# A change to a kernel

A Trainium2 kernel in Tile for eight cores. Each change is traced through the code before it is run; then its result is given, and at the end why.

## The inputs

From the reference program:

~~~python
D_MODEL = 1024
BATCH = 1
SEQ = 512
DEPTH = 2
HEAD_DIM = 64
N_HEADS_TOTAL = D_MODEL // HEAD_DIM
A_Q_HEADS = N_HEADS_TOTAL // 4
A_KV_HEADS = max(1, A_Q_HEADS // 2)
B_HEADS = (N_HEADS_TOTAL - A_Q_HEADS) // 2
C_HEADS = N_HEADS_TOTAL - A_Q_HEADS - B_HEADS
A_Q_W = A_Q_HEADS * HEAD_DIM
A_KV_W = A_KV_HEADS * HEAD_DIM
B_W = B_HEADS * HEAD_DIM
C_W = C_HEADS * HEAD_DIM
MIX_W = A_Q_W + B_W + C_W
IN_COLS = A_Q_W + 2 * A_KV_W + 3 * B_W + 3 * C_W
GRID_W = 64
AXIAL_THETA = 10000.0
NA_ROWS_MAX = 8
NA_COLS = 16
C_BRANCHES = ((128, 1), (512, 4), (2048, 16))
ROPE_THETA = 500000.0
ROPE_DIMS = HEAD_DIM // 4
Q_BLOCK = 128
N_EXPERTS = 16
EC_CAPACITY = 2
D_FF_EXPERT = 1024
D_PLE = 256
EPS = 1e-6
NEG_INF = -1e30
kernel_name = "hybrid_parallel_heads_ec_moe_encoder"
_drawn_inputs = setup_float32
def setup_float32(seed: int = 0) -> dict:
    key = jax.random.key(0)
    ks = jax.random.split(key, 20)
    f32 = jnp.float32
    nrm = lambda k, shape, sc: jax.random.normal(k, shape, f32) * sc
    gain = lambda k, shape: 1.0 + 0.05 * jax.random.normal(k, shape, f32)
    return {
        "x": nrm(ks[0], (BATCH, SEQ, D_MODEL), 1.0),
        "p": nrm(ks[1], (DEPTH, BATCH, SEQ, D_PLE), 1.0),
        "g_mix": gain(ks[2], (DEPTH, D_MODEL)),
        "w_in": nrm(ks[3], (DEPTH, D_MODEL, IN_COLS), D_MODEL ** -0.5),
        "qk_gain": gain(ks[4], (DEPTH, 3, 2, HEAD_DIM)),
        "na_bias": nrm(ks[5], (DEPTH, B_HEADS, 2 * NA_ROWS_MAX - 1, 2 * NA_COLS - 1), 0.1),
        "g_out": gain(ks[6], (DEPTH, MIX_W)),
        "w_out": nrm(ks[7], (DEPTH, MIX_W, D_MODEL), MIX_W ** -0.5),
        "g_ffn": gain(ks[8], (DEPTH, D_MODEL)),
        "w_router": nrm(ks[9], (DEPTH, D_MODEL, N_EXPERTS), D_MODEL ** -0.5),
        "w_gate": nrm(ks[10], (DEPTH, N_EXPERTS, D_MODEL, D_FF_EXPERT), D_MODEL ** -0.5),
        "w_up": nrm(ks[11], (DEPTH, N_EXPERTS, D_MODEL, D_FF_EXPERT), D_MODEL ** -0.5),
        "w_down": nrm(ks[12], (DEPTH, N_EXPERTS, D_FF_EXPERT, D_MODEL), D_FF_EXPERT ** -0.5),
        "g_ple": gain(ks[13], (DEPTH, D_MODEL)),
        "w_ple_gate": nrm(ks[14], (DEPTH, D_MODEL, D_MODEL), D_MODEL ** -0.5),
        "w_ple_proj": nrm(ks[15], (DEPTH, D_PLE, D_MODEL), D_PLE ** -0.5),
    }
def setup_float32(seed=0):
    import zlib
    import numpy as np
    out = dict(_drawn_inputs(seed))
    spreads = {}
    factors = {'g_ple': 6.114}
    for name, (base, spread) in spreads.items():
        noise = np.random.default_rng([zlib.crc32(name.encode()), seed]).standard_normal(out[name].shape)
        drawn = base * np.exp(spread * noise) if base else spread * noise
        out[name] = __import__('jax').numpy.asarray(drawn.astype(out[name].dtype))
    for name, factor in factors.items():
        out[name] = (out[name] * factor).astype(out[name].dtype)
    return out
def setup_inputs():
    return {k: jnp.asarray(v).astype(jnp.bfloat16) for k, v in setup_float32(0).items()}
~~~

## The kernel

This version passes the check below.

~~~python
import numpy as np
import ml_dtypes
import concourse.bass as bass
import concourse.tile as tile
from concourse import mybir
BF = mybir.dt.bfloat16
F32 = mybir.dt.float32
I32 = mybir.dt.int32
AF = mybir.ActivationFunctionType
OP = mybir.AluOpType
AX = mybir.AxisListType
G8 = [list(range(8))]
NEG = -1e30
EPS = 1e-6
L, T, D, E = 2, 512, 1024, 16
SLOTS = 64
def input_shard_spec():
    ax = ("core_a", "core_b", "hbm")
    return {
        "w_gate": (None, ax, None, None),
        "w_up": (None, ax, None, None),
        "w_down": (None, ax, None, None),
        "p": (None, None, ax, None),
    }
def _tables():
    bf = ml_dtypes.bfloat16
    pos = np.arange(T)
    inv_ax = 10000.0 ** (-np.arange(0, 32, 2, dtype=np.float64) / 32)
    inv_1d = 500000.0 ** (-np.arange(0, 16, 2, dtype=np.float64) / 16)
    cs = np.zeros((3, 128, 2, T), np.float64)
    cs[:, :, 0, :] = 1.0
    perm = np.zeros((3, 128, 128), np.float32)
    for hd in range(2):
        for base, ang in ((0, (pos // 64)[None, :] * inv_ax[:, None]), (32, (pos % 64)[None, :] * inv_ax[:, None])):
            lo = hd * 64 + base
            for j in range(16):
                cs[0, lo + j, 0] = cs[0, lo + 16 + j, 0] = np.cos(ang[j])
                cs[0, lo + j, 1] = -np.sin(ang[j])
                cs[0, lo + 16 + j, 1] = np.sin(ang[j])
                perm[0, lo + 16 + j, lo + j] = 1.0
                perm[0, lo + j, lo + 16 + j] = 1.0
        ang = pos[None, :] * inv_1d[:, None]
        lo = hd * 64
        for j in range(8):
            cs[2, lo + j, 0] = cs[2, lo + 8 + j, 0] = np.cos(ang[j])
            cs[2, lo + j, 1] = -np.sin(ang[j])
            cs[2, lo + 8 + j, 1] = np.sin(ang[j])
            perm[2, lo + 8 + j, lo + j] = 1.0
            perm[2, lo + j, lo + 8 + j] = 1.0
    bt = np.zeros((3, 128, 896), np.float32)
    p = np.arange(128)[:, None]
    u = np.arange(896)[None, :]
    c, c2 = p % 64, u % 64
    cst = np.clip(c - 8, 0, 48)
    bt[1] = np.where((c2 >= cst) & (c2 < cst + 16), 0.0, NEG)
    d = p + 384 - u
    cnt = (np.abs(d) <= 64).astype(int) + ((d % 4 == 0) & (np.abs(d) <= 256)) + (d % 16 == 0)
    bt[2] = np.where(cnt > 0, np.log(np.maximum(cnt, 1)), NEG)
    flag = np.zeros((8, 4, 1), np.float32)
    flag[2:5] = 1.0
    idx = (511 - np.arange(T)).astype(np.int32).reshape(8, 64, 1)
    sel = np.zeros((6, 2, 128), np.float32)
    sel[0:3, 0] = 1
    sel[3:6, 1] = 1
    ones_blk = np.zeros((128, 128), np.float32)
    ones_blk[:64, :64] = 1
    ones_blk[64:, 64:] = 1
    rev = np.zeros((128, 128), np.float32)
    for i in range(128):
        rev[(i // 64) * 64 + 63 - i % 64, i] = 1
    cb = np.stack([np.eye(128), np.ones((128, 128)), ones_blk, rev, np.full((128, 128), 1.5)], axis=1).astype(bf)
    iota = np.broadcast_to(np.arange(64, dtype=np.float32)[None, :], (128, 64))
    cf = np.concatenate([iota, 2 * iota - 511], axis=1).astype(np.float32)
    csp = np.concatenate([cs.reshape(3, 128, 1024), perm], axis=2).astype(bf)
    bthi = bt.astype(bf)
    btlo = (bt - bthi.astype(np.float32)).astype(bf)
    return dict(csp=csp, bt=np.stack([bthi, btlo], axis=2), flag=flag, idx=idx, sel=sel.astype(bf), cb=cb, cf=cf)
def kernel(tc, ins, outs):
    nc = tc.nc
    tb = _tables()
    dr = {k: nc.inline_tensor(v, name="tab_" + k) for k, v in tb.items()}
    pid = nc.partition_id()
    typ = (pid + 1) // 3
    uu = (typ + 1) // 2
    t2 = typ * typ
    q_off = pid * 128 + t2 * 256
    k_off = pid * 64 + uu * pid * 64 + t2 * 192 + typ * 192 + 256
    v_off = pid * 64 + uu * pid * 64 + t2 * 64 + typ * 576 + 384
    k_off1 = k_off + uu * 64
    v_off1 = v_off + uu * 64
    hb = nc.s_assert_within((pid * 2 - 4) * typ * (2 - typ), 0, 4, skip_runtime_bounds_check_because="pid is in 0..7")
    typ = nc.s_assert_within(typ, 0, 2, skip_runtime_bounds_check_because="pid is in 0..7")
    q_off = nc.s_assert_within(q_off, 0, 2048, skip_runtime_bounds_check_because="pid is in 0..7")
    k_off, k_off1, v_off, v_off1 = (nc.s_assert_within(v, 0, 2752, skip_runtime_bounds_check_because="pid is in 0..7") for v in (k_off, k_off1, v_off, v_off1))
    scratch = nc.dram_tensor("rpb_scratch", [4, 640], BF)
    import contextlib
    with contextlib.ExitStack() as st:
        cpool = st.enter_context(tc.tile_pool(name="const", bufs=1))
        wpool = st.enter_context(tc.tile_pool(name="w", bufs=1))
        work = st.enter_context(tc.tile_pool(name="work", bufs=1))
        pp = st.enter_context(tc.tile_pool(name="ps", bufs=8, space=bass.MemoryType.PSUM))
        nc.scalar.preload_act_table_set("natural_log_exp_and_others")
        def ps(shape, dt=F32):
            return pp.tile(shape, dt, name="b", tag="b")
        wz = work.tile([128, T], BF, name="wz", tag="qsq", bufs=2)
        nc.vector.memset(wz[:], 0.0)
        wps = ps([128, T])
        for i in range(18):
            nc.tensor.matmul(wps[:], wz[:, 0:128], wz[:], start=(i == 0), stop=(i == 17))
        x_halves = [work.tile([128, 2, D], BF, name="x_half", tag=f"yrecv{h}") for h in range(2)]
        x_blk = [x_halves[b // 2][:, b % 2, :] for b in range(4)]
        for b in range(4):
            nc.sync.dma_start(out=x_blk[b], in_=ins["x"][0, b * 128:(b + 1) * 128, :])
        zz = cpool.tile([4, 640], BF, name="zz")
        nc.vector.memset(zz[:], 0.0)
        flag = cpool.tile([4, 1], F32, name="flag")
        nc.sync.dma_start(out=flag[:], in_=dr["flag"][bass.ds(pid, 1), :, :].rearrange("o p t -> p (o t)"))
        for l in range(L):
            nc.sync.dma_start(
                out=zz[2 * l:2 * l + 2, 64:64 + 465],
                in_=ins["na_bias"][l, bass.ds(hb, 2), :, :].rearrange("h a b -> h (a b)"))
        cb = cpool.tile([128, 5, 128], BF, name="cb")
        nc.sync.dma_start(out=cb[:], in_=dr["cb"][:, :, :])
        identb, onesb, blkb, revb, onesb15 = (cb[:, i, :] for i in range(5))
        vec = cpool.tile([64, 128], BF, name="vec")
        for i, nm in enumerate(("g_mix", "g_out", "g_ffn", "g_ple")):
            nc.scalar.dma_start(out=vec[i * 16:(i + 1) * 16, :], in_=ins[nm][:, :].rearrange("l (c p) -> (l c) p", p=128))
        vecq = cpool.tile([4, 128], BF, name="vecq")
        for l in range(L):
            for half in range(2):
                nc.gpsimd.dma_start(
                    out=vecq[2 * l:2 + 2 * l, 64 * half:64 * half + 64],
                    in_=ins["qk_gain"][l, bass.ds(typ, 1), :, :].rearrange("o k d -> (o k) d"))
        def load_w3(l, eng):
            t = wpool.tile([128, 8, 3, 128], BF, name=f"w3_{l}", tag="w3")
            wr = ins["w_in"][l].rearrange("(c p) n -> p c n", p=128)
            eng.dma_start(out=t[:, :, 0, :], in_=wr[:, :, bass.ds(q_off, 128)])
            if l == 0:
                nc.vector.tensor_scalar(zz[:], zz[:], flag[:, 0:1], None, OP.mult)
                nc.sync.dma_start(out=scratch[:, :], in_=zz[:])
            eng.dma_start(out=t[:, :, 1, 0:64], in_=wr[:, :, bass.ds(k_off, 64)])
            eng.dma_start(out=t[:, :, 1, 64:128], in_=wr[:, :, bass.ds(k_off1, 64)])
            eng.dma_start(out=t[:, :, 2, 0:64], in_=wr[:, :, bass.ds(v_off, 64)])
            eng.dma_start(out=t[:, :, 2, 64:128], in_=wr[:, :, bass.ds(v_off1, 64)])
            return t
        w3 = [load_w3(0, nc.sync), None]
        csp = cpool.tile([128, 1152], BF, name="csp")
        nc.sync.dma_start(out=csp[:], in_=dr["csp"][bass.ds(typ, 1), :, :].rearrange("o p t -> p (o t)"))
        perm = csp[:, 1024:1152]
        bts, btraw = {}, {}
        def load_bt(l, eng):
            for hd in range(2):
                raw = work.tile([128, 468], BF, name="btraw", tag="btraw", bufs=2)
                for half, row0 in ((0, 1), (1, 0)):
                    base = scratch[2 * l + hd, :]
                    src = bass.AP(tensor=base.tensor, offset=base.offset + 64 + row0 * 31 + 15 - 63,
                                  ap=[[1, 64], [1, 468]])
                    eng.dma_start(out=raw[64 * half:64 * half + 64, :], in_=src)
                btraw[l, hd] = raw
        evs = []
        def make_bt(l):
            for hd in range(2):
                raw = btraw[l, hd]
                bt = cpool.tile([128, 896], F32, name=f"bt{l}{hd}", tag="bt", bufs=2)
                for hf in range(2):
                    rv = ps([128, 448])
                    w0 = raw[:, 217 * hf:217 * hf + 1]
                    win = bass.AP(tensor=w0.tensor, offset=w0.offset, ap=[list(w0.ap[0]), [31, 7], [1, 64]])
                    nc.tensor.matmul(rv[:], revb, win, start=True, stop=False)
                    for k_ in range(2):
                        nc.tensor.matmul(rv[:], identb, btc[:, k_, 448 * hf:448 * hf + 448], start=False, stop=(k_ == 1))
                    evs.append((bt[:, 448 * hf:448 * hf + 448], rv))
                bts[l, hd] = bt
        def evac_bt(behind=None):
            for o_, rv in evs:
                op = nc.scalar.copy(o_, rv[:])
                if behind is not None:
                    after(op, behind)
            evs.clear()
        load_bt(0, nc.sync)
        btc = cpool.tile([128, 2, 896], BF, name="btc")
        nc.sync.dma_start(out=btc[:], in_=dr["bt"][bass.ds(typ, 1), :, :, :].rearrange("o p k t -> p (o k) t"))
        x_own = work.tile([64, D], BF, name="x_own", tag="x_own")
        nc.gpsimd.dma_start(out=x_own[:], in_=ins["x"][0, bass.ds(pid * 64, 64), :])
        idx = cpool.tile([64, 1], I32, name="idx")
        nc.gpsimd.dma_start(out=idx[:], in_=dr["idx"][bass.ds(pid, 1), :, :].rearrange("o p t -> p (o t)"))
        sel = cpool.tile([6, 2, 128], BF, name="sel")
        nc.gpsimd.dma_start(out=sel[:], in_=dr["sel"][:, :, :])
        cf = cpool.tile([128, 128], F32, name="cf")
        nc.gpsimd.dma_start(out=cf[:], in_=dr["cf"][:, :])
        wr_t, p_own = [], []
        for l in range(L):
            t = cpool.tile([128, 8, E], BF, name=f"wr{l}")
            nc.gpsimd.dma_start(out=t[:], in_=ins["w_router"][l].rearrange("(c p) e -> p c e", p=128))
            wr_t.append(t)
            t = cpool.tile([64, 256], BF, name=f"p_own{l}")
            nc.gpsimd.dma_start(out=t[:], in_=ins["p"][l, 0, :, :])
            p_own.append(t)
        wq = []
        def after(later, earlier):
            tc.add_manual_dep(later.ins, earlier.ins.name,
                              mybir.DependencyInfo(mybir.DependencyClass.Sync, mybir.DependencyReason.DATA),
                              reason="order of the loads")
        def wdma(out, in_):
            d = nc.sync.dma_start(out=out, in_=in_)
            depth = 4 if len(wq) < 56 else 3
            if len(wq) >= depth:
                after(d, wq[-depth])
            wq.append(d)
        def load_big(src):
            t = wpool.tile([128, 8, D], BF, name="wbig", tag="wbig", bufs=7)
            r = src.rearrange("(c p) n -> p c n", p=128)
            for c in range(8):
                wdma(t[:, c, :], r[:, c, :])
            return t
        W = []
        for l in range(L):
            w = {}
            w["out"] = load_big(ins["w_out"][l])
            for e in range(2):
                w["g", e] = load_big(ins["w_gate"][l, e])
                w["u", e] = load_big(ins["w_up"][l, e])
            for e in range(2):
                w["d", e] = wpool.tile([128, 8, D], BF, name="wbig", tag="wbig", bufs=7)
            for nb in range(2):
                for f in range(0, 8, 2):
                    for e in range(2):
                        wdma(w["d", e][:, f:f + 2, 512 * nb:512 * nb + 512],
                             ins["w_down"][l, e].rearrange("(c p) n -> p c n", p=128)[:, f:f + 2, 512 * nb:512 * nb + 512])
            w["pg"] = load_big(ins["w_ple_gate"][l])
            W.append(w)
        epsc = cpool.tile([128, 2], F32, name="epsc")
        nc.vector.memset(epsc[:, 0:1], EPS)
        nc.vector.memset(epsc[:, 1:2], float(np.log(0.125)))
        eps = epsc[:, 0:1]
        vps = ps([128, 64], BF)
        nc.tensor.transpose(vps[:], vec[:], identb[0:64, 0:64])
        gains = cpool.tile([128, 64], F32, name="gains")
        nc.vector.tensor_copy(gains[:], vps[:])
        def gain(i, l):
            return gains[:, i * 16 + l * 8:i * 16 + l * 8 + 8]
        def a_tiles(l):
            return [work.tile([128, 8, 4, 64], BF, name=f"aT{l}{h}", tag=f"big{h}") for h in range(2)]
        aT = a_tiles(0)
        ssx = work.tile([128, 4], F32, name="ssx")
        lnx = work.tile([128, 4], F32, name="lnx")
        rx = work.tile([128, 4], F32, name="rx")
        junk = work.tile([128, D], BF, name="junk", tag="hsend")
        ssx2 = work.tile([128, 4, 2], F32, name="ssx2")
        for b in range(4):
            nc.scalar.activation(junk[:, 0:512], x_blk[b][:, 0:512], AF.Square, accum_out=ssx2[:, b, 0:1])
            junk2 = work.tile([128, D], BF, name="junk2", tag="y")
            nc.vector.scalar_tensor_tensor(junk2[:, 0:512], x_blk[b][:, 512:1024], 1.0, x_blk[b][:, 512:1024], OP.mult, OP.mult,
                                           accum_out=ssx2[:, b, 1:2])
            nc.vector.tensor_tensor(ssx[:, b:b + 1], ssx2[:, b, 0:1], ssx2[:, b, 1:2], OP.add)
            nc.scalar.activation(lnx[:, b:b + 1], ssx[:, b:b + 1], AF.Ln, bias=eps, scale=1.0 / D)
            nc.scalar.activation(rx[:, b:b + 1], lnx[:, b:b + 1], AF.Exp, scale=-0.5)
            if b:
                nc.vector.tensor_scalar(x_blk[b - 1], x_blk[b - 1], rx[:, b - 1:b], None, OP.mult)
        nc.vector.tensor_scalar(x_blk[3], x_blk[3], rx[:, 3:4], None, OP.mult)
        for h in range(2):
            for cg in range(4):
                tp = ps([128, 2, 2, 128], BF)
                for b in range(2):
                    for c in range(2):
                        c8 = cg * 2 + c
                        nc.tensor.transpose(tp[:, c, b, :], x_blk[2 * h + b][:, c8 * 128:(c8 + 1) * 128], identb)
                for c in range(2):
                    c8 = cg * 2 + c
                    o = aT[c8 // 4][:, 4 * h:4 * h + 4, c8 % 4, :]
                    i_ = tp[:, c, :, :].rearrange("p b (h t) -> p (b h) t", h=2)
                    if cg % 2 == 0 or (h, cg) == (1, 3):
                        nc.vector.tensor_scalar(o, i_, gain(0, 0)[:, c8:c8 + 1], None, OP.mult)
                    else:
                        nc.scalar.activation(o, i_, AF.Copy, scale=gain(0, 0)[:, c8:c8 + 1])
        gq = cpool.tile([128, 4], F32, name="gq")
        gqb = cpool.tile([128, 4], BF, name="gqb")
        gqp = cpool.tile([128, 4], F32, name="gqp")
        rope = {}
        def rope_tables(l_):
            for j in range(2):
                t = work.tile([128, 2, T], BF, name="rope", tag="f6", bufs=2)
                nc.vector.tensor_scalar(t[:, 0, :], csp[:, 0:512], gq[:, 2 * l_ + j:2 * l_ + j + 1], None, OP.mult)
                nc.vector.tensor_scalar(t[:, 1, :], csp[:, 512:1024], gqp[:, 2 * l_ + j:2 * l_ + j + 1], None, OP.mult)
                rope[l_, j] = t
        hT = cpool.tile([128, 8, 64], F32, name="hT")
        pT = [cpool.tile([128, 2, 64], BF, name=f"pT{l}") for l in range(L)]
        def own_tokens():
            xps = ps([128, 8, 64], BF)
            for c in range(8):
                nc.tensor.transpose(xps[:, c, :], x_own[:, c * 128:(c + 1) * 128], identb[0:64, 0:64])
            nc.scalar.copy(hT[:], xps[:])
            pps = ps([128, 4, 64], BF)
            for l_ in range(L):
                for c in range(2):
                    nc.tensor.transpose(pps[:, 2 * l_ + c, :], p_own[l_][:, c * 128:(c + 1) * 128], identb[0:64, 0:64])
            for l_ in range(L):
                nc.vector.tensor_copy(pT[l_][:], pps[:, 2 * l_:2 * l_ + 2, :])
        def warm(n, src):
            t = ps([128, T])
            for i in range(n):
                nc.tensor.matmul(t[:], identb, src, start=(i == 0), stop=(i == n - 1))
        for l in range(L):
            w = W[l]
            if l == 1:
                aown = work.tile([128, 8, 64], BF, name="aown", tag="hn")
                sq = work.tile([128, 8, 64], BF, name="sq", tag="sq")
                hg = work.tile([128, 8, 64], F32, name="hg", tag="hg")
                s = ps([128, 64])
                for c0, c1 in cuts:
                    cs_ = slice(c0, c1)
                    nc.scalar.activation(sq[:, cs_, :], hT[:, cs_, :], AF.Square)
                    nc.vector.tensor_tensor(hg[:, cs_, :], hT[:, cs_, :],
                                            gain(0, 1)[:, cs_].unsqueeze(2).to_broadcast([128, c1 - c0, 64]), OP.mult)
                    for c in range(c0, c1):
                        nc.tensor.matmul(s[:], onesb, sq[:, c, :], start=(c == 0), stop=(c == 7))
                warm(5, sq[:].rearrange("p c t -> p (c t)"))
                r = work.tile([128, 64], F32, name="r", tag="r")
                nc.scalar.activation(r[:], s[:], AF.Ln, bias=eps, scale=1.0 / D)
                nc.scalar.activation(r[:], r[:], AF.Exp, scale=-0.5)
                for h in range(2):
                    hs = slice(4 * h, 4 * h + 4)
                    aown_op = nc.vector.tensor_tensor(aown[:, hs, :], hg[:, hs, :], r[:].unsqueeze(1).to_broadcast([128, 4, 64]), OP.mult)
                aT = a_tiles(1)
                with tc.collective(replica_groups=G8, shared_outs=[t[:] for t in aT], sems=2) as cc:
                    for h in range(2):
                        cc.remote_dma_broadcast_einops(aT[h][:], aown[:, 4 * h:4 * h + 4, :], remote_sem=cc.sems[h],
                                                       repeat="R p c t -> S p R c t")
                    for h in range(2):
                        cc.wait_inc(cc.sems[h], 16, acquire=[aT[h][:]])
                evac_bt(aown_op)
                warm(6, aown[:].rearrange("p c t -> p (c t)"))
            pqk = [ps([128, T]) for _ in range(2)]
            for ch in range(2):
                for j in range(2):
                    for c in range(4 * ch, 4 * ch + 4):
                        nc.tensor.matmul(pqk[j][:], w3[l][:, c, j, :], aT[ch][:, :, c % 4, :], start=(c == 0), stop=(c == 7))
            if l == 0:
                vqs = ps([128, 4], BF)
                nc.tensor.transpose(vqs[:], vecq[:], identb[0:4, 0:4])
                nc.vector.tensor_copy(gq[:], vqs[:])
                nc.vector.tensor_copy(gqb[:], vqs[:])
                gps_ = ps([128, 4])
                nc.tensor.matmul(gps_[:], perm, gqb[:])
                nc.vector.tensor_copy(gqp[:], gps_[:])
                rope_tables(0)
                make_bt(0)
                evac_bt()
            if l == 1:
                rope_tables(1)
            sqs, qgs = [], []
            for j in range(2):
                qg = work.tile([128, T], BF, name="qg", tag="qg", bufs=2)
                nc.scalar.copy(qg[:], pqk[j][:])
                sq = work.tile([128, T], BF, name="qsq", tag="qsq", bufs=2)
                nc.vector.tensor_tensor(sq[:], qg[:], qg[:], OP.mult)
                sqs.append(sq)
                qgs.append(qg)
            qk = []
            for j in range(2):
                s = ps([128, T])
                nc.tensor.matmul(s[:], blkb, sqs[j][:])
                pr = ps([128, T])
                nc.tensor.matmul(pr[:], perm, qgs[j][:])
                lnr = work.tile([128, T], F32, name="lnr", tag="f5", bufs=3)
                nc.scalar.activation(lnr[:], s[:], AF.Ln, bias=eps, scale=1.0 / 64)
                r = work.tile([128, T], BF, name="rq", tag="rq", bufs=2)
                if j == 0:
                    nc.scalar.activation(r[:], lnr[:], AF.Exp, bias=epsc[:, 1:2], scale=-0.5)
                else:
                    nc.scalar.activation(r[:], lnr[:], AF.Exp, scale=-0.5)
                t1 = work.tile([128, T], BF, name="t1", tag="t1", bufs=3)
                nc.vector.tensor_tensor(t1[:], qgs[j][:], rope[l, j][:, 0, :], OP.mult)
                t2_ = work.tile([128, T], BF, name="t2", tag="t2", bufs=3)
                nc.vector.tensor_tensor(t2_[:], pr[:], rope[l, j][:, 1, :], OP.mult)
                nc.vector.tensor_tensor(t1[:], t1[:], t2_[:], OP.add)
                qn = work.tile([128, T], BF, name=f"qn{j}", tag=f"qn{j}")
                nc.vector.tensor_tensor(qn[:], t1[:], r[:], OP.mult)
                qk.append(qn)
            pv = ps([128, 4, 128])
            for b in range(4):
                for c in range(8):
                    for h2 in range(2):
                        nc.tensor.matmul(pv[64 * h2:64 * h2 + 64, b, :], aT[c // 4][:, 2 * b + h2, c % 4, :], w3[l][:, c, 2, :],
                                         start=(c == 0), stop=(c == 7))
            V = work.tile([128, 4, 128], BF, name="V", tag="V")
            nc.scalar.copy(V[:], pv[:])
            osb = work.tile([128, 4, 128], BF, name="osb", tag="osb")
            lsum = work.tile([128, 4, 2], F32, name="lsum", tag="lsum")
            nmx = work.tile([128, 4, 2], F32, name="nmx", tag="nmx")
            rl = work.tile([128, 4, 2], F32, name="rl", tag="rl")
            op_ = ps([128, 4, 2, 64])
            sS, sP, sPT = {}, {}, {}
            def att_s(i):
                b, hd = divmod(i, 2)
                po = slice(64 * hd, 64 * hd + 64)
                sS[i] = ps([128, T])
                nc.tensor.matmul(sS[i][:], qk[0][po, b * 128:(b + 1) * 128], qk[1][po, :])
            def att_p(i):
                b, hd = divmod(i, 2)
                sb = work.tile([128, T], F32, name="sb", tag="f5", bufs=3)
                nc.vector.tensor_tensor_reduce(sb[:], sS[i][:], bts[l, hd][:, 384 - 128 * b:896 - 128 * b], -1.0, -NEG,
                                               OP.add, OP.min, accum_out=nmx[:, b, hd:hd + 1])
                sP[i] = work.tile([128, T], BF, name="P", tag="t1", bufs=3)
                nc.scalar.activation(sP[i][:], sb[:], AF.Exp, bias=nmx[:, b, hd:hd + 1], scale=-1.0,
                                     accum_out=lsum[:, b, hd:hd + 1])
            def att_t(i):
                tp = ps([128, 4, 128], BF)
                for kb in range(4):
                    nc.tensor.transpose(tp[:, kb, :], sP[i][:, kb * 128:(kb + 1) * 128], identb)
                sPT[i] = work.tile([128, 4, 128], BF, name="PT", tag="t2", bufs=3)
                if i in (2, 5):
                    nc.scalar.copy(sPT[i][:], tp[:])
                else:
                    nc.vector.tensor_copy(sPT[i][:], tp[:])
            def att_o(i):
                b, hd = divmod(i, 2)
                po = slice(64 * hd, 64 * hd + 64)
                for kb in range(4):
                    nc.tensor.matmul(op_[:, b, hd, :], sPT[i][:, kb, :], V[:, kb, po], start=(kb == 0), stop=(kb == 3))
            att_s(0)
            att_s(1)
            att_p(0)
            for i in range(10):
                if i + 2 < 8:
                    att_s(i + 2)
                if i + 1 < 8:
                    att_p(i + 1)
                if i < 8:
                    att_t(i)
                if 1 <= i <= 8:
                    att_o(i - 1)
            if l == 0:
                own_tokens()
            otp = ps([128, 4, 128], BF)
            nc.vector.reciprocal(rl[:], lsum[:])
            nc.vector.tensor_tensor(osb[:].rearrange("p b (h d) -> p b h d", h=2), op_[:],
                                    rl[:].unsqueeze(3).to_broadcast([128, 4, 2, 64]), OP.mult)
            for b in range(4):
                nc.tensor.transpose(otp[:, b, :], osb[:, b, :], identb)
            oT = work.tile([128, 8, 64], BF, name="oT", tag="oT")
            nc.vector.tensor_copy(oT[:].rearrange("p s t -> p (s t)"), otp[:].rearrange("p b t -> p (b t)"))
            mixr = work.tile([128, 8, 64], BF, name="mixr", tag="mixr")
            with tc.collective(replica_groups=G8, shared_outs=[mixr[:]], sems=1) as cc:
                (rs,) = cc.sems
                cc.remote_dma_broadcast_einops(mixr[:], oT[:], remote_sem=rs, rearrange="R p S t -> S p R t")
                cc.wait_inc(rs, 16, acquire=[mixr[:]])
            warm(5, oT[:].rearrange("p s t -> p (s t)"))
            msq = work.tile([128, 8, 64], BF, name="msq", tag="sq")
            nc.vector.tensor_tensor(msq[:], mixr[:], mixr[:], OP.mult)
            s = ps([128, 3, 64])
            for gi, rr in enumerate((range(0, 2), range(2, 5), range(5, 8))):
                for r_ in rr:
                    nc.tensor.matmul(s[:, gi, :], onesb if gi else onesb15, msq[:, r_, :], start=(r_ == rr[0]), stop=(r_ == rr[-1]))
            warm(3, msq[:].rearrange("p r t -> p (r t)"))
            mg = work.tile([128, 8, 64], BF, name="mg", tag="mg")
            nc.vector.tensor_tensor(mg[:], mixr[:], gain(1, l).unsqueeze(2).to_broadcast([128, 8, 64]), OP.mult)
            r3 = work.tile([128, 3, 64], F32, name="r3", tag="r3")
            nc.scalar.activation(r3[:], s[:], AF.Ln, bias=eps, scale=1.0 / 384)
            r3b = work.tile([128, 3, 64], BF, name="r3b", tag="r3b")
            nc.scalar.activation(r3b[:], r3[:], AF.Exp, scale=-0.5)
            for gi, (a, n) in enumerate(((0, 2), (2, 3), (5, 3))):
                nc.vector.tensor_tensor(mg[:, a:a + n, :], mg[:, a:a + n, :],
                                        r3b[:, gi, :].unsqueeze(1).to_broadcast([128, n, 64]), OP.mult)
            hgb = work.tile([128, 8, 64], BF, name="hgb", tag="hn")
            hsq = work.tile([128, 8, 64], BF, name="hsq", tag="sq")
            for hf in range(2):
                pa = ps([128, 4, 64])
                hs = slice(4 * hf, 4 * hf + 4)
                for dc in range(4):
                    for r_ in range(8):
                        nc.tensor.matmul(pa[:, dc, :], w["out"][:, r_, (4 * hf + dc) * 128:(4 * hf + dc + 1) * 128], mg[:, r_, :],
                                         start=(r_ == 0), stop=(r_ == 7))
                nc.vector.tensor_tensor(hT[:, hs, :], hT[:, hs, :], pa[:], OP.add)
                nc.scalar.activation(hsq[:, hs, :], hT[:, hs, :], AF.Square)
                nc.vector.tensor_tensor(hgb[:, hs, :], hT[:, hs, :], gain(2, l)[:, hs].unsqueeze(2).to_broadcast([128, 4, 64]), OP.mult)
            lg = ps([64, E + 1])
            for c in range(8):
                nc.tensor.matmul(lg[:, E:E + 1], hsq[:, c, :], onesb[:, 0:1], start=(c == 0), stop=(c == 7))
            for c in range(8):
                nc.tensor.matmul(lg[:, 0:E], hgb[:, c, :], wr_t[l][:, c, :], start=(c == 0), stop=(c == 7))
            ht_ps = [ps([64, 4, 128], BF) for _ in range(2)]
            for c in range(8):
                nc.tensor.transpose(ht_ps[c // 4][:, c % 4, :], hgb[:, c, :], identb)
            sm = work.tile([64, 6], F32, name="sm", tag="sm")
            nc.scalar.activation(sm[:, 4:5], lg[:, E:E + 1], AF.Ln, bias=eps[0:64, :], scale=1.0 / D)
            nc.scalar.activation(sm[:, 5:6], sm[:, 4:5], AF.Exp, scale=-0.5)
            rcol = sm[:, 5:6]
            nc.vector.reduce_max(sm[:, 0:1], lg[:, 0:E], axis=AX.X)
            nc.vector.tensor_scalar(sm[:, 1:2], sm[:, 0:1], rcol, -1.0, OP.mult, OP.mult)
            aff = work.tile([64, E], F32, name="aff", tag="aff")
            nc.scalar.activation(aff[:], lg[:, 0:E], AF.Exp, bias=sm[:, 1:2], scale=rcol, accum_out=sm[:, 2:3])
            hsend = work.tile([64, 8, 128], BF, name="hsend", tag="hsend")
            nc.scalar.activation(hsend[:, 0:4, :], ht_ps[0][:], AF.Copy, scale=rcol)
            nc.vector.reciprocal(sm[:, 3:4], sm[:, 2:3])
            nc.vector.tensor_scalar(aff[:], aff[:], sm[:, 3:4], 1e-30, OP.mult, OP.add)
            affi = aff[:].bitcast(I32)
            nc.vector.scalar_tensor_tensor(affi, affi, -512, idx[:].to_broadcast([64, E]), OP.bitwise_and, OP.bitwise_or)
            parts = work.tile([64, E, 3], BF, name="parts", tag="parts")
            kv = aff[:].bitcast(BF).rearrange("p (e h) -> p e h", h=2)[:, :, 1]
            nc.gpsimd.tensor_copy(parts[:, :, 0], kv)
            r1 = work.tile([64, E], F32, name="r1", tag="r1")
            nc.vector.tensor_tensor(r1[:], aff[:], kv, OP.subtract)
            mv = r1[:].bitcast(BF).rearrange("p (e h) -> p e h", h=2)[:, :, 1]
            nc.gpsimd.tensor_copy(parts[:, :, 1], mv)
            nc.vector.tensor_tensor(parts[:, :, 2], r1[:], mv, OP.subtract)
            at_ps = ps([48, 64], BF)
            nc.tensor.transpose(at_ps[:], parts[:].rearrange("p e k -> p (e k)"), identb[0:64, 0:64])
            affT = work.tile([48, 64], BF, name="affT", tag="affT")
            nc.vector.tensor_copy(affT[:], at_ps[:])
            nc.vector.tensor_scalar(hsend[:, 4:8, :], ht_ps[1][:], rcol, None, OP.mult)
            rows = work.tile([6, 8, 64], BF, name="rows", tag="rows")
            hall = [work.tile([128, 4, 512], BF, name="hall", tag=f"big{h}") for h in range(2)]
            with tc.collective(replica_groups=G8, shared_outs=[rows[:], hall[0][:], hall[1][:]], sems=3) as cc:
                cc.remote_dma_broadcast_einops(rows[:], affT[:], remote_sem=cc.sems[0], rearrange="R (S e) t -> S e R t")
                for h in range(2):
                    cc.remote_dma_broadcast_einops(hall[h][:], hsend[:, 4 * h:4 * h + 4, :].rearrange("p c d -> p (c d)"),
                                                   remote_sem=cc.sems[1 + h], repeat="R (p j) f -> S (R p) j f", sizes={"j": 4})
                cc.wait_inc(cc.sems[0], 16, acquire=[rows[:]])
                for h in range(2):
                    cc.wait_inc(cc.sems[1 + h], 16, acquire=[hall[h][:]])
            warm(4, hgb[:].rearrange("p c t -> p (c t)"))
            rowsf = rows[:].rearrange("k r t -> k (r t)")
            bcs = []
            for e in range(2):
                pair = []
                for _ in range(2):
                    bc = ps([128, T])
                    nc.tensor.matmul(bc[:], sel[:, e, :], rowsf)
                    pair.append(bc)
                bcs.append(pair)
                if e == 0:
                    cps = ps([128, 4, 2])
                    for j in range(4):
                        nc.tensor.matmul(cps[:, j, :], rows[:].rearrange("k r (u j) -> k j (r u)", j=4)[:, j, :], sel[:, :, 0])
            col = work.tile([128, 4, 2], F32, name="col", tag="col")
            nc.vector.tensor_copy(col[:], cps[:])
            ncol = work.tile([128, 4, 2], F32, name="ncol", tag="ncol")
            nc.vector.tensor_scalar(ncol[:], cps[:], -1.0, None, OP.mult)
            rkv = [work.tile([128, 2], F32, name="rkv", tag="rkv", bufs=2) for _ in range(2)]
            rka = [work.tile([128, 2], F32, name="rka", tag="rka", bufs=2) for _ in range(2)]
            Sel = work.tile([128, 2, 4, SLOTS], BF, name="Sel", tag="Sel")
            Selg = work.tile([128, 4, 2, SLOTS], BF, name="Selg", tag="Selg")
            xg = [work.tile([128, 8, 64], BF, name="xg", tag=f"xg{e}") for e in range(2)]
            for e in range(2):
                for j in range(4):
                    if j < 2:
                        jk2 = work.tile([128, T], BF, name="jk2", tag="qsq", bufs=2)
                        nc.vector.tensor_scalar(jk2[:], bcs[e][0][:], col[:, j, e:e + 1], None, OP.is_gt, OP.add,
                                                accum_out=rkv[e][:, j:j + 1])
                        if e == 0 and j == 0:
                            warm(4, jk2[:])
                    else:
                        jk3 = work.tile([128, T], BF, name="jk3", tag="qg", bufs=2)
                        nc.scalar.activation(jk3[:], bcs[e][1][:], AF.Sign, bias=ncol[:, j, e:e + 1], accum_out=rka[e][:, j - 2:j - 1])
                for h in range(2):
                    nc.vector.tensor_tensor(Sel[:, e, 2 * h:2 * h + 2, :],
                                            cf[:, 64 * h:64 * h + 64].unsqueeze(1).to_broadcast([128, 2, 64]),
                                            (rka if h else rkv)[e][:].unsqueeze(2).to_broadcast([128, 2, 64]), OP.is_equal)
                nc.gpsimd.tensor_tensor(Selg[:, :, e, :], Sel[:, e, :, :], col[:, :, e].unsqueeze(2).to_broadcast([128, 4, 64]), OP.mult)
                for half in range(2):
                    gp = ps([128, 4, 64])
                    for c in range(4):
                        for j in range(4):
                            nc.tensor.matmul(gp[:, c, :], hall[half][:, j, c * 128:(c + 1) * 128], Sel[:, e, j, :],
                                             start=(j == 0), stop=(j == 3))
                    if half:
                        nc.scalar.copy(xg[e][:, 4:8, :], gp[:])
                    else:
                        nc.vector.tensor_copy(xg[e][:, 0:4, :], gp[:])
            hid = []
            SelT = work.tile([128, T], BF, name="SelT", tag="SelT")
            for e in range(2):
                def prod(pt, wt, f0):
                    for f in range(pt.shape[1]):
                        for c in range(8):
                            nc.tensor.matmul(pt[:, f, :], wt[:, c, (f0 + f) * 128:(f0 + f + 1) * 128], xg[e][:, c, :],
                                             start=(c == 0), stop=(c == 7))
                gps = ps([128, 8, 64])
                prod(gps, w["g", e], 0)
                ex = work.tile([128, 8, 64], F32, name="ex", tag="f6", bufs=2)
                sil = nc.scalar.activation(ex[:], gps[:], AF.Exp, scale=-1.0)
                nc.scalar.activation(ex[:], ex[:], AF.Ln, bias=1.0)
                nc.scalar.activation(ex[:], ex[:], AF.Exp, scale=-1.0)
                nc.vector.tensor_tensor(ex[:], gps[:], ex[:], OP.mult)
                hd_ = work.tile([128, 8, 64], BF, name="hid", tag="qg", bufs=2)
                for h in range(2):
                    ups = ps([128, 4, 64])
                    prod(ups, w["u", e], 4 * h)
                    nc.vector.tensor_tensor(hd_[:, 4 * h:4 * h + 4, :], ex[:, 4 * h:4 * h + 4, :], ups[:], OP.mult)
                hid.append(hd_)
                if e == 0:
                    wpp = wpool.tile([128, 2, D], BF, name="wpp", tag="w3")
                    d_ = nc.gpsimd.dma_start(out=wpp[:], in_=ins["w_ple_proj"][l].rearrange("(c p) n -> p c n", p=128))
                    after(d_, sil)
            sgp = ps([128, 4, 128], BF)
            for j in range(4):
                nc.tensor.transpose(sgp[:, j, :], Selg[:, j, :, :].rearrange("p e s -> p (e s)"), identb)
            nc.vector.tensor_copy(SelT[:].rearrange("p (q j) -> p j q", j=4), sgp[:])
            y = work.tile([128, 2, 512], BF, name="y", tag="y")
            ysend = [work.tile([128, 8, 4, 64], BF, name="ysend", tag=f"big{h}") for h in range(2)]
            yrecv = [work.tile([128, 8, 4, 64], BF, name="yrecv", tag=f"yrecv{h}") for h in range(2)]
            yps = {}
            def down(nb, fs):
                for f in fs:
                    for e in range(2):
                        if f == 0:
                            yps[nb, e] = ps([128, 512])
                        nc.tensor.matmul(yps[nb, e][e * 64:(e + 1) * 64, :], hid[e][:, f, :], w["d", e][:, f, nb * 512:(nb + 1) * 512],
                                         start=(f == 0), stop=(f == 7))
            def yev(nb):
                nc.vector.tensor_copy(y[0:64, nb, :], yps[nb, 0][0:64, :])
                nc.scalar.copy(y[64:128, nb, :], yps[nb, 1][64:128, :])
            def scatter(nb):
                for dc in range(4):
                    sp_ = ps([128, 8, 64])
                    nc.tensor.matmul(sp_[:].rearrange("p s t -> p (s t)"), y[:, nb, dc * 128:(dc + 1) * 128], SelT[:])
                    if dc % 2:
                        nc.scalar.copy(ysend[nb][:, :, dc, :], sp_[:])
                    else:
                        nc.vector.tensor_copy(ysend[nb][:, :, dc, :], sp_[:])
            down(0, range(8))
            yev(0)
            down(1, range(8))
            scatter(0)
            with tc.collective(replica_groups=G8, shared_outs=[t[:] for t in yrecv], sems=2) as cc:
                cc.remote_dma_broadcast_einops(yrecv[0][:], ysend[0][:], remote_sem=cc.sems[0], rearrange="R p S c t -> S p R c t")
                yev(1)
                scatter(1)
                cc.remote_dma_broadcast_einops(yrecv[1][:], ysend[1][:], remote_sem=cc.sems[1], rearrange="R p S c t -> S p R c t")
                for h in range(2):
                    cc.wait_inc(cc.sems[h], 16, acquire=[yrecv[h][:]])
            pj = ps([128, 8, 64])
            for dc in range(8):
                for kc in range(2):
                    nc.tensor.matmul(pj[:, dc, :], wpp[:, kc, dc * 128:(dc + 1) * 128], pT[l][:, kc, :],
                                     start=(kc == 0), stop=(kc == 1))
            pjs = work.tile([128, 8, 64], F32, name="pjs", tag="pjs")
            nc.scalar.copy(pjs[:], pj[:])
            if l == 0:
                w3[1] = load_w3(1, nc.gpsimd)
            if l == 0:
                load_bt(1, nc.gpsimd)
            warm(4, ysend[1][:].rearrange("p s c t -> p (s c t)")[:, 0:512])
            hg = work.tile([128, 8, 64], BF, name="hg2", tag="hn")
            sq = work.tile([128, 8, 64], BF, name="sq2", tag="sq")
            for h in range(2):
                hs = slice(4 * h, 4 * h + 4)
                rp = ps([128, 256])
                for r_ in range(8):
                    nc.tensor.matmul(rp[:], identb, yrecv[h][:, r_, :, :].rearrange("p c t -> p (c t)"), start=(r_ == 0), stop=(r_ == 7))
                nc.vector.tensor_tensor(hT[:, hs, :], hT[:, hs, :], rp[:].rearrange("p (c t) -> p c t", c=4), OP.add)
                nc.scalar.activation(sq[:, hs, :], hT[:, hs, :], AF.Square)
                nc.vector.tensor_tensor(hg[:, hs, :], hT[:, hs, :], gain(3, l)[:, hs].unsqueeze(2).to_broadcast([128, 4, 64]), OP.mult)
            s = ps([128, 64])
            for c in range(8):
                nc.tensor.matmul(s[:], onesb, sq[:, c, :], start=(c == 0), stop=(c == 7))
            rg = work.tile([128, 64], F32, name="rg", tag="r")
            nc.scalar.activation(rg[:], s[:], AF.Ln, bias=eps, scale=1.0 / D)
            nc.scalar.activation(rg[:], rg[:], AF.Exp, scale=-0.5)
            zps = []
            cuts = ((0, 5), (5, 8))
            for c0, c1 in cuts:
                zp = ps([128, c1 - c0, 64])
                for ec in range(c1 - c0):
                    for c in range(8):
                        nc.tensor.matmul(zp[:, ec, :], w["pg"][:, c, (c0 + ec) * 128:(c0 + ec + 1) * 128], hg[:, c, :],
                                         start=(c == 0), stop=(c == 7))
                zps.append(zp)
            if l == 0:
                make_bt(1)
            if l == L - 1:
                ob = work.tile([128, 8, 64], BF, name="ob", tag="mg")
            for h, (c0, c1) in enumerate(cuts):
                hs = slice(c0, c1)
                ez = work.tile([128, c1 - c0, 64], F32, name="ez", tag="f6", bufs=2)
                nc.vector.tensor_tensor(ez[:], zps[h][:], rg[:].unsqueeze(1).to_broadcast([128, c1 - c0, 64]), OP.mult)
                nc.scalar.activation(ez[:], ez[:], AF.Exp, scale=-1.0)
                nc.scalar.activation(ez[:], ez[:], AF.Ln, bias=1.0)
                nc.scalar.activation(ez[:], ez[:], AF.Exp, scale=-1.0)
                nc.vector.tensor_tensor(ez[:], pjs[:, hs, :], ez[:], OP.mult)
                nc.vector.tensor_tensor((ob if l == L - 1 else hT)[:, hs, :], hT[:, hs, :], ez[:], OP.add)
        oall = [work.tile([128, 4, 512], BF, name="oall", tag=f"big{h}") for h in range(2)]
        osend = work.tile([64, 2, 512], BF, name="osend", tag="hsend")
        out_v = outs[0][0].rearrange("(q j) d -> q j d", j=4)
        with tc.collective(replica_groups=G8, shared_outs=[t[:] for t in oall], sems=2) as cc:
            for h in range(2):
                ot_ps = ps([64, 4, 128], BF)
                for c in range(4):
                    nc.tensor.transpose(ot_ps[:, c, :], ob[:, 4 * h + c, :], identb)
                if h:
                    nc.scalar.copy(osend[:, h, :], ot_ps[:].rearrange("p c d -> p (c d)"))
                else:
                    nc.vector.tensor_copy(osend[:, h, :], ot_ps[:].rearrange("p c d -> p (c d)"))
                cc.remote_dma_broadcast_einops(oall[h][:], osend[:, h, :], remote_sem=cc.sems[h],
                                               repeat="R (p j) f -> S (R p) j f", sizes={"j": 4})
            for h in range(2):
                cc.wait_inc(cc.sems[h], 16, acquire=[oall[h][:]])
        for h in range(2):
            nc.sync.dma_start(out=out_v[:, :, 512 * h:512 * h + 512], in_=oall[h][:])
~~~

## The check

Each version is built for the chip and then run in the instruction-level simulator with its race detector on. The run must end, and the outputs must be finite and agree with the reference within bounds. A version can fail by a data race, a semaphore race, a deadlock, NaN or inf, wrong values, a read of memory that it has not written, or a refusal by the build. The simulator fills memory that was never written with NaN and refuses most reads of bytes that still belong to an earlier tile. Tile gives a tile its slot at its first write; tiles of one tag take their slots in the order in which the code first writes them, while other ready work may be reordered; a deadlock over slots is found when the kernel is built.

## Change 1, to the kernel above

~~~diff
--- before.py
+++ after.py
@@ -3,6 +3,8 @@
 import concourse.bass as bass
 import concourse.tile as tile
 from concourse import mybir
+from concourse.kernels.custom_comms.operand import get_peer_info
+from concourse.libnrt import PhysicalAddress, logical_to_physical_core_id
 BF = mybir.dt.bfloat16
 F32 = mybir.dt.float32
 I32 = mybir.dt.int32
@@ -681,20 +683,29 @@
                 nc.vector.tensor_tensor(ez[:], pjs[:, hs, :], ez[:], OP.mult)
                 nc.vector.tensor_tensor((ob if l == L - 1 else hT)[:, hs, :], hT[:, hs, :], ez[:], OP.add)
         oall = [work.tile([128, 4, 512], BF, name="oall", tag=f"big{h}") for h in range(2)]
-        osend = work.tile([64, 2, 512], BF, name="osend", tag="hsend")
-        out_v = outs[0][0].rearrange("(q j) d -> q j d", j=4)
+        osend = [work.tile([64, 512], BF, name="osend", tag=("hsend", "parts2")[h]) for h in range(2)]
+        out_v = outs[0][0].rearrange("(s p) d -> p s d", p=128)
         with tc.collective(replica_groups=G8, shared_outs=[t[:] for t in oall], sems=2) as cc:
             for h in range(2):
                 ot_ps = ps([64, 4, 128], BF)
                 for c in range(4):
                     nc.tensor.transpose(ot_ps[:, c, :], ob[:, 4 * h + c, :], identb)
                 if h:
-                    nc.scalar.copy(osend[:, h, :], ot_ps[:].rearrange("p c d -> p (c d)"))
+                    nc.scalar.copy(osend[h][:], ot_ps[:].rearrange("p c d -> p (c d)"))
                 else:
-                    nc.vector.tensor_copy(osend[:, h, :], ot_ps[:].rearrange("p c d -> p (c d)"))
-                cc.remote_dma_broadcast_einops(oall[h][:], osend[:, h, :], remote_sem=cc.sems[h],
-                                               repeat="R (p j) f -> S (R p) j f", sizes={"j": 4})
-            for h in range(2):
-                cc.wait_inc(cc.sems[h], 16, acquire=[oall[h][:]])
+                    nc.vector.tensor_copy(osend[h][:], ot_ps[:].rearrange("p c d -> p (c d)"))
+            for arm in tc.SwitchCoreId([mybir.EngineType.Pool], n=512):
+                r_ = arm.logical % 8
+                def core(rank):
+                    return PhysicalAddress.from_phys(
+                        logical_to_physical_core_id(arm.logical - r_ + rank, arm.node_id_4), node_id=arm.node_id_4)
+                to = get_peer_info(arm.pa, core(0))
+                for h in range(2):
+                    cc.remote_dma(oall[h][64 * (r_ % 2):64 * (r_ % 2) + 64, r_ // 2, :], osend[h][:], remote_sem=cc.sems[h],
+                                  pid=to.peer_pid, routing_id=to.peer_routing_id, dma_engine_mask=to.peer_dma_mask)
+                if r_ == 0:
+                    n_in = sum(bin(get_peer_info(core(k), core(0)).peer_dma_mask).count("1") for k in range(8))
+                    for h in range(2):
+                        cc.wait_inc(cc.sems[h], n_in, acquire=[oall[h][:]])
         for h in range(2):
             nc.sync.dma_start(out=out_v[:, :, 512 * h:512 * h + 512], in_=oall[h][:])
~~~

### Trace

1. The hunks in order.
 - Imports: adds `get_peer_info`, `PhysicalAddress` and `logical_to_physical_core_id`.
 - `osend`: one `[64, 2, 512]` tile of tag `hsend` becomes two `[64, 512]` tiles, tags `hsend` and the new `parts2`.
 - `out_v`: token split changes from `(q j)` to `(s p)` with p=128.
 - The two PSUM evacuations write `osend[h][:]`.
 - The two broadcasts and the waits for 16 on every core are removed.
 - A `SwitchCoreId` on Pool sends two `cc.remote_dma` per core to rank 0. Only `r_ == 0` waits, for `n_in`, on each of two semaphores.
 - The two final loads into `outs` are unchanged and stay outside the switch.

2. Does the extra tag fit? The total is near the limit, so bytes per partition are added with padding to 32.
 - The const pool holds 21696: zz 1280, flag 32, cb 1280, vec and vecq 512, csp 2304, bt 7168, btc 3584, idx 32, sel and cf 1024, wr 512, p_own 1024, epsc 32, gains 256, gq/gqb/gqp 96, hT 2048, pT 512.
 - The weight pool holds 6144 + 7·16384 = 120832.
 - The large work tags hold 67840: yrecv and big 16384, f5 6144, f6 4096, t1 and t2 6144, btraw 1920, eleven of 2048 (qsq, x_own, hsend, y, hg, qg, rq, qn, xg, pjs pairs or singles) that make 20480 for those ten names, and the remainder 12672 over hn, sq, V, osb, oT, mixr, mg, rows, Sel, Selg, SelT, r, r3, r3b.
 - The small work tags come to 800.
 - The total is 211168, and `parts2` adds 1024 for 212192. The Trainium skill's SBUF page gives about 208 KiB usable, 212992 bytes. About 800 bytes remain.

3. The eleven in step 2 is a slip: the names with 2048 are the ten listed, giving 20480. With 12672 for the rest, 16384 + 6144 + 4096 + 6144 + 1920 + 20480 + 12672 = 67840, so the total stands.

4. Are the evacuations legal? `ot_ps` is `[64, 4, 128]` bf16, 1 KiB per partition, within one bank. VectorE writes `osend[0]` and ScalarE writes `osend[1]`, each 512 columns, the number that the rearranged source has. Each half is filled before its send reads it. The old `hsend` reader, the layer-1 broadcast, is a tile of the same tag that Tile releases. `parts2` has no earlier tile.

5. Does the new geometry place tokens correctly? Rank r writes `oall[h][64 * (r_ % 2):..., r_ // 2, :]`, and `out_v` maps token = 128·s + p.
 - Rank 0: partitions 0–63, s=0, tokens 0–63.
 - Rank 3: partitions 64–127, s=1, tokens 192–255.
 - Rank 7: partitions 64–127, s=3, tokens 448–511.
 Rank r owns tokens 64r to 64r+63, as `bass.ds(pid * 64, 64)` in the load of `x_own` shows. Column half h is 512h onward. Source and destination both have shape `[64, 512]`. Eight ranks cover all 128 partitions and four s values with no overlap on core 0.

6. Does core 0's count match? The earlier broadcasts waited for 16 over eight senders, two increments each. Here the wait is the sum over k of set bits in `get_peer_info(core(k), core(0)).peer_dma_mask`, and sender k passes the mask of the same ordered pair, `get_peer_info(arm.pa, core(0))`. If each engine in the mask contributes one, the sum is exactly the full count for each half, so neither an early pass nor a missing increment is visible. `cc.sems[0]` and `cc.sems[1]` are separate, so half 1 cannot satisfy the wait of half 0. The internals of `remote_dma` and of the collective's ready signals are not printed; no fault is drawn from them.

7. Can a core hang? Cores 1–7 do not wait on those semaphores, and nothing is sent to them. Core 0 receives from all eight ranks, itself included. No wait cycle appears in these lines.

8. Who writes `oall` on cores 1–7? The deleted lines were `cc.remote_dma_broadcast_einops(oall[h][:], osend[:, h, :], ...)`, which reached every core, and an unconditional `cc.wait_inc(cc.sems[h], 16, acquire=[oall[h][:]])`. In the new arm for r_ = 1, `to = get_peer_info(arm.pa, core(0))`, so both transfers land in core 0's SBUF. For r_ = 4 and r_ = 7 the destination is again core 0. No printed line addresses cores 1–7, and no local instruction writes `oall` there.

9. Do cores 1–7 read it? The last lines run for every core: `nc.sync.dma_start(out=out_v[:, :, 512 * h:512 * h + 512], in_=oall[h][:])`. They stand after the collective and outside `if r_ == 0`. On core 1, `oall[0]` has tag `big0`. The tag's earlier tiles are `aT`, `hall` and `ysend`; the last writes there are layer 1's `ysend[0]` from `scatter(0)`, 4096 bytes per partition covering the whole slot. So the bytes are initialised and finite, but they belong to `ysend`. `oall[1]` in `big1` likewise holds `ysend[1]`.

10. Could `shared_outs=[t[:] for t in oall]` close this? It names the tiles for the exchange and lets Tile place them, but it moves no bytes to cores 1–7; on those cores the acquisition was carried by `wait_inc`, now under `if r_ == 0`. The stated check refuses most reads of bytes that still belong to an earlier tile, and this is such a read. If only core 0's output were compared and stale reads elsewhere were tolerated, core 0's result would be right by steps 5 and 6; that depends on how far the check looks beyond core 0, which is unprinted.

11. Weighing: space, shapes, token layout, counts and progress close for core 0. The remaining fault is on every schedule: seven cores read `oall` slots that hold layer 1's `ysend`. The stale read precedes any comparison of values, so a refused read is the likeliest first failure, with wrong outputs on those cores behind it. The forecast is a failing check with some room for a pass if only core 0 counts.

Verdict before the run: it reads memory that it has not written, or goes out of bounds (chance of passing: 33 in 100).

### Result

The version read memory that it had not written, or went out of bounds.

~~~text
concourse.bass_interp.WorkerFailure: Worker process crashed during simulation: 2 (exit code 1), 4 (exit code 1), 5 (exit code 1), 6 (exit code 1), 7 (exit code 1), 8 (exit code 1)
Worker 2 raised RuntimeError: Attempt to read data for sbuf tensor oall_2729 (id: 270) accessed memory that's potentially conflicting with
- ysend_2512 (line 603, id: 259)
(The other workers' errors are in this exception's `raised`, and on stderr.)
~~~

## Trying a fix

Step 9 found this fault: on worker 2, `oall_2729` (id 270) still lies over `ysend_2512` (id 259, line 603) when the final loads read it. Only core 0 receives data, so both loads must run only there; its arm holds their waits.

~~~diff
--- before.py
+++ after.py
@@ -708,4 +708,4 @@
                     for h in range(2):
                         cc.wait_inc(cc.sems[h], n_in, acquire=[oall[h][:]])
-        for h in range(2):
-            nc.sync.dma_start(out=out_v[:, :, 512 * h:512 * h + 512], in_=oall[h][:])
+                    for h in range(2):
+                        nc.gpsimd.dma_start(out=out_v[:, :, 512 * h:512 * h + 512], in_=oall[h][:])
~~~

Cores 1 to 7 no longer read `oall`. On core 0 each load follows its own `wait_inc` in the arm and waits for `n_in`; Pool issues it because the switch covers Pool. No space is added. The open risks are a check that wants the output from every core, a wrong `n_in`, and a second fault behind the refused read. The first weighs most. Chance of passing: 64 in 100.

The patched version passed the check.

The run confirms that the loads were the fault and that the check accepts cores 1 to 7 writing no output; it was not run on a chip. The patch cures the fault. "both loads must run only there" is too strong: sending `oall` to every core would also serve. It gives up the `nc.sync` queue for the loads, which Pool now issues, and the copies of the output on the other seven cores. No other printed line reads `oall`.

## Why change 1 failed

The rule is the check's own statement: most reads of bytes that still belong to an earlier tile are refused, and a wait supplies no writer. Before the change, the broadcasts to all cores filled `oall` on each core ahead of the loads. Moving `cc.wait_inc` under `if r_ == 0` is not the cause, since the join pads the other arms' counts: the read there is ordered but has no data. On a chip (not run) the failing version's other cores would store old finite `ysend` bytes as their output, which is wrong there; the patched run shows only that the check does not need an output from those cores.

The trace in hindsight. The forecast was right. Steps 8 and 9 decided it.

Step 7 is false in "Cores 1–7 do not wait on those semaphores": in the failing version their final read comes after the join and waits for `n_in`, the largest count over the arms, up to which the join pads them. Step 1's "Only `r_ == 0` waits" is false for the same reason. Step 2's "eleven of 2048" is ten, as step 3 says; the totals 211168 and 212192 stand.

The patched version's pass settles step 10's doubt about how far the check looks: it accepts cores that write no output. It also supports the count in step 6 in the simulator.

To carry over. When a broadcast to all cores becomes sends to fewer cores, look for every later read of the destination that still runs on a core left out, and for who writes those bytes there.
